# A change to a kernel

A Trainium2 kernel in Tile for eight cores. Each change is traced through the code before it is run; then its result is given, and at the end why.

## The inputs

From the reference program:

~~~python
D_MODEL = 1024
BATCH = 1
SEQ = 512
DEPTH = 1
HEAD_DIM = 64
ROT_DIM = HEAD_DIM // 4
ROPE_THETA = 500000.0
BLOCK = 128
A_Q_HEADS = 16
A_KV_HEADS = 4
A_WINDOW = 128
B_GROUPS = ((128, 1), (512, 4), (2048, 16))
B_NG = len(B_GROUPS)
B_HEADS_PER_GROUP = 4
B_HEADS = B_NG * B_HEADS_PER_GROUP
A_Q_W = A_Q_HEADS * HEAD_DIM
A_KV_W = A_KV_HEADS * HEAD_DIM
B_W = B_HEADS * HEAD_DIM
SPLITS = (A_Q_W, A_Q_W + A_KV_W, A_Q_W + 2 * A_KV_W, A_Q_W + 2 * A_KV_W + B_W, A_Q_W + 2 * A_KV_W + 2 * B_W)
IN_W = A_Q_W + 2 * A_KV_W + 3 * B_W
A_OUT_W = A_Q_W
B_OUT_W = B_HEADS_PER_GROUP * HEAD_DIM
N_BRANCH = 2
D_FF = ((8 * D_MODEL // 3 + 255) // 256) * 256
DN_ALPHA = (2 * DEPTH) ** 0.25
DN_BETA = (8 * DEPTH) ** -0.25
LN_EPS = 1e-5
NEG = -1e30
kernel_name = "hybrid_gated_window_dilated_encoder_layer"
_drawn_inputs = setup_float32
def setup_float32(seed: int = 0) -> dict:
    key = jax.random.key(0)
    ks = jax.random.split(key, 16)
    f32 = jnp.float32
    n = lambda k, shape, sc: jax.random.normal(k, shape, f32) * sc
    x = jax.random.normal(ks[0], (BATCH, SEQ, D_MODEL), f32)
    w_in = n(ks[1], (DEPTH, D_MODEL, IN_W), D_MODEL ** -0.5)
    col_scale = np.ones((IN_W,), np.float32)
    col_scale[SPLITS[1]:SPLITS[2]] = DN_BETA
    col_scale[SPLITS[4]:] = DN_BETA
    w_in = w_in * jnp.asarray(col_scale)
    a_sink = n(ks[2], (DEPTH, A_Q_HEADS), 0.5)
    w_gate = n(ks[3], (DEPTH, D_MODEL, N_BRANCH * D_MODEL), D_MODEL ** -0.5)
    b_gate = n(ks[4], (DEPTH, N_BRANCH * D_MODEL), 0.1)
    w_br_a = n(ks[5], (DEPTH, A_OUT_W, D_MODEL), A_OUT_W ** -0.5)
    w_br_b = n(ks[6], (DEPTH, B_OUT_W, D_MODEL), B_OUT_W ** -0.5)
    w_out = n(ks[7], (DEPTH, D_MODEL, D_MODEL), DN_BETA * D_MODEL ** -0.5)
    ln1_g = 1.0 + n(ks[8], (DEPTH, D_MODEL), 0.02)
    ln1_b = n(ks[9], (DEPTH, D_MODEL), 0.02)
    w_ff_gate = n(ks[10], (DEPTH, D_MODEL, D_FF), D_MODEL ** -0.5)
    w_ff_up = n(ks[11], (DEPTH, D_MODEL, D_FF), D_MODEL ** -0.5)
    w_ff_down = n(ks[12], (DEPTH, D_FF, D_MODEL), DN_BETA * D_FF ** -0.5)
    ln2_g = 1.0 + n(ks[13], (DEPTH, D_MODEL), 0.02)
    ln2_b = n(ks[14], (DEPTH, D_MODEL), 0.02)
    return {"x": x, "w_in": w_in, "a_sink": a_sink, "w_gate": w_gate, "b_gate": b_gate,
            "w_br_a": w_br_a, "w_br_b": w_br_b, "w_out": w_out, "ln1_g": ln1_g, "ln1_b": ln1_b,
            "w_ff_gate": w_ff_gate, "w_ff_up": w_ff_up, "w_ff_down": w_ff_down,
            "ln2_g": ln2_g, "ln2_b": ln2_b}
def setup_float32(seed=0):
    import zlib
    import numpy as np
    out = dict(_drawn_inputs(seed))
    spreads = {}
    factors = {'a_sink': 28.054,
     'w_gate': 5.626,
     'b_gate': 33.163,
     'w_br_a': 2.975,
     'w_br_b': 3.147,
     'ln1_g': 2.879,
     'ln1_b': 2.736,
     'ln2_g': 7.546,
     'ln2_b': 7.888}
    for name, (base, spread) in spreads.items():
        noise = np.random.default_rng([zlib.crc32(name.encode()), seed]).standard_normal(out[name].shape)
        drawn = base * np.exp(spread * noise) if base else spread * noise
        out[name] = __import__('jax').numpy.asarray(drawn.astype(out[name].dtype))
    for name, factor in factors.items():
        out[name] = (out[name] * factor).astype(out[name].dtype)
    return out
def setup_inputs():
    return {k: jnp.asarray(v).astype(jnp.bfloat16) for k, v in setup_float32(0).items()}
~~~

## The kernel

This version passes the check below.

~~~python
import numpy as np
import ml_dtypes
import concourse.bass as bass
from concourse import mybir
BF = mybir.dt.bfloat16
F32 = mybir.dt.float32
AF = mybir.ActivationFunctionType
OP = mybir.AluOpType
AX = mybir.AxisListType
ALL = ("core_a", "core_b", "hbm")
GROUPS = [list(range(8))]
S, D = 512, 1024
ALPHA = 2.0 ** 0.25
EPS = 1e-5
NEG = -1e30
HC = ((0, 128), (256, 96), (128, 128))
ET = mybir.EngineType
ORDER = (
    "PQ RQ RaQ P1 TQ R1 Ra1 P0 EQ T1 P3 R0 Ea1 Ra0 T0 P2 Ea0 Ra3 R3 SA01 R2 Ra2 SA00 T3 Qa0 Ea3 MA01 MA00 XA01 "
    "Q0 XA00 NA01 DA01 NA00 DA00 ZA01 T2 R4 Ra4 Qa1 VA01 Q1 Ea2 ZA00 T4 R5 Ra5 SA11 VA00 SA10 E4 Ea4 O0 MA11 "
    "T5 SA21 W0 Ea5 g00 XA11 E5 MA21 NA11 MA10 XA21 g01 DA11 XA10 NA21 DA21 n00 NA10 SB0 DA10 k00 n01 k01 ZA11 "
    "MB0 ZA21 Gg0 VA11 SA20 VA21 ZA10 MA20 g10 XB0 VA10 NB0 SB1 XA20 DB0 n10 Z0B0 NA20 MB1 Z1B0 DA20 k10 V0B0 "
    "O1 V1B0 ZA20 W1 SA31 VA20 OB0 XB1 g11 MA31 WB0 NB1 XA31 G0 DB1 O2 NA31 n11 Z0B1 DA31 k11 Z1B1 W2 SA30 "
    "V0B1 oB0 YA0 Gg1 MA30 V1B1 XA30 TS NA30 YB0 t10 DA30 ZA31 OB1 t20 ZA30 VA31 WB1 VA30 MX0 O3 m00 m10 W3 "
    "Ko1 WO0 G1 oB1 YA1 r_0 q_0 PM0 YB1 c10 t11 sq0 u_0 t21 ho0 Ko4 MX1 hf0 HT0 m11 e00 e10 m01 Gb0 Ga0 Ko2 "
    "WO1 FE00 r_1 q_1 PM1 FO00 c11 sq1 u_1 FO01 sl00 ho1 hf1 hm00 HT1 FO02 sl01 e01 e11 hm01 Ga1 Gb1 sl02 hm02 "
)
ON_ACT = {"DA00", "DA10", "DA20", "DA31", "W1", "W2", "W3", "WB0"}
EA_DVE = {"Ea0", "Ea2"}
EV_DVE = {("A01", 0), ("A20", 0)}
def input_shard_spec():
    return {
        "w_gate": (None, None, ALL),
        "b_gate": (None, ALL),
        "w_ff_gate": (None, None, ALL),
        "w_ff_up": (None, None, ALL),
        "w_ff_down": (None, ALL, None),
    }
def _tables():
    bf = ml_dtypes.bfloat16
    half = 8
    inv = 500000.0 ** (-np.arange(half, dtype=np.float32) / half)
    ang = np.arange(S, dtype=np.float32)[:, None] * inv[None, :].astype(np.float32)
    c, s = np.cos(ang), np.sin(ang)
    rope = np.concatenate([c, c, -s, s], 1).astype(np.float32)
    rope_nat = rope.reshape(4, 128, 32).transpose(1, 0, 2)
    t_own = lambda p: p + 2 * np.arange(2)[None, :] + 4 * np.arange(128)[:, None]
    rope_own = np.stack([rope[t_own(p)] for p in range(2)])
    q = np.arange(128)[:, None]
    k = np.arange(128)[None, :]
    left = np.where(k >= q, 0.0, NEG)
    right = np.where(k <= q, 0.0, NEG)
    ident = np.eye(128)
    cst = np.concatenate([ident, left, right], 1).astype(bf)
    mb = np.zeros((2, 128, 2, 640), np.float32)
    for par in range(2):
        own = (par + 2 * np.arange(2)[:, None] + 4 * np.arange(128)[None, :])
        for p in range(2):
            t = own[:, 64 * p:64 * p + 64].reshape(128)
            kk = 128 * p + np.arange(384)
            mb[par, :, p, 0:384] = np.where(np.abs(t[:, None] - kk[None, :]) <= 64, 0.0, NEG)
            for e in range(2):
                dt = np.abs(own[e, 64 * p:64 * p + 64][:, None] - own[e][None, :])
                mb[par, e * 64:e * 64 + 64, p, 384:512] = np.where(dt <= 256, 0.0, NEG)
                mb[par, e * 64:e * 64 + 64, p, 512:640] = np.where(dt % 16 == 0, 0.0, NEG)
    mb = mb.reshape(2, 128, 1280).astype(bf)
    m = np.arange(128)
    pair = np.where(m[:, None] % 32 == m[None, :] % 32, 1.0 / D, 0.0).astype(np.float32)
    return rope_nat.reshape(128, 128), rope_own.reshape(2, 128, 64), cst, mb, pair
def kernel(tc, ins, outs):
    nc = tc.nc
    rope_nat_c, rope_own_c, cst_c, mb_c, pair_c = _tables()
    d_rn = nc.inline_tensor(np.ascontiguousarray(rope_nat_c), name="c_rope_nat")
    d_ro = nc.inline_tensor(np.ascontiguousarray(rope_own_c), name="c_rope_own")
    d_cst = nc.inline_tensor(np.ascontiguousarray(cst_c), name="c_cst")
    d_mb = nc.inline_tensor(np.ascontiguousarray(mb_c), name="c_mb")
    d_pair = nc.inline_tensor(np.ascontiguousarray(pair_c), name="c_pair")
    x = ins["x"][0]
    w_in = ins["w_in"][0]
    out = outs[0][0]
    wiv = w_in.rearrange("(j p) c -> p j c", p=128)
    with tc.tile_pool(name="sb", bufs=1) as sb, tc.tile_pool(name="wk", bufs=4) as wk, \
            tc.manual_schedule(engines={ET.PE, ET.Activation, ET.DVE, ET.SP}):
        pid_p = nc.tensor.partition_id()
        pid_g = nc.gpsimd.partition_id()
        cst = sb.tile([128, 384], BF, name="cst")
        ident = cst[:, 0:128]
        nc.sync.dma_start(out=ident, in_=d_cst[:, 0:128])
        xs = [sb.tile([128, 1024], BF, name=f"xs{i}") for i in range(4)]
        for i in range(4):
            nc.sync.dma_start(out=xs[i][:], in_=x[i * 128:(i + 1) * 128, :])
        wa = sb.tile([128, 8, 384], BF, name="wa")
        wo = sb.tile([128, 8, 448], BF, name="wo")
        pid_s = nc.sync.partition_id()
        jj = pid_s // 2
        nc.sync.dma_start(out=wa[:, :, 0:128], in_=wiv[:, :, bass.ds(pid_s * 128, 128)])
        for n, base in enumerate((1024, 2304, 1280, 3072)):
            nc.sync.dma_start(out=wa[:, :, 128 + n * 64:192 + n * 64], in_=wiv[:, :, bass.ds(jj * 64 + base, 64)])
        for n, base in enumerate((1536, 1792, 2048, 2560, 2816, 3328, 3584)):
            nc.sync.dma_start(out=wo[:, :, n * 64:(n + 1) * 64], in_=wiv[:, :, bass.ds(jj * 64 + base, 64)])
        wg = sb.tile([128, 8, 256], BF, name="wg")
        nc.sync.dma_start(out=wg[:], in_=ins["w_gate"][0].rearrange("(j p) c -> p j c", p=128))
        bg = sb.tile([128, 256], BF, name="bg")
        nc.gpsimd.memset(bg[:], 0.0)
        nc.sync.dma_start(out=bg[0:1], in_=ins["b_gate"][:, :])
        mb = sb.tile([128, 2, 640], BF, name="mb")
        nc.sync.dma_start(out=mb[:], in_=d_mb[bass.ds(pid_s % 2, 1)].rearrange("o p (n c) -> p (o n) c", n=2))
        rn = sb.tile([128, 4, 32], F32, name="rn")
        nc.gpsimd.dma_start(out=rn[:], in_=d_rn[:, :].rearrange("p (n c) -> p n c", n=4))
        nc.gpsimd.dma_start(out=cst[:, 128:384], in_=d_cst[:, 128:384])
        ro = sb.tile([128, 2, 32], F32, name="ro")
        par_g = pid_g % 2
        nc.gpsimd.dma_start(out=ro[:], in_=d_ro[bass.ds(par_g, 1)].rearrange("o p (n c) -> p (o n) c", n=2))
        sink = sb.tile([128, 2], BF, name="sink")
        nc.gpsimd.dma_start(
            out=sink[:], in_=ins["a_sink"][0:1, bass.ds(pid_g * 2, 2)].broadcast_to([128, 2]))
        pair = sb.tile([128, 128], F32, name="pair")
        xr = sb.tile([128, 2, 256], BF, name="xr")
        lnp = {nm: sb.tile([128, 256], BF, name=nm) for nm in ("ln1_g", "ln1_b", "ln2_g", "ln2_b")}
        def load_rows():
            for p in range(2):
                nc.sync.dma_start(out=xr[:, p, :],
                                  in_=x[bass.ds(pid_s * 32 + 256 * p, 32), :].rearrange("t (c f) -> c t f", c=4))
            nc.sync.dma_start(out=pair[:], in_=d_pair[:, :])
            for nm, t in lnp.items():
                nc.sync.dma_start(out=t[:],
                                  in_=ins[nm][0:1, :].rearrange("o (c f) -> c o f", c=4).broadcast_to([4, 32, 256]))
        wbb = sb.tile([128, 4, 1024], BF, name="wbb")
        wba = [sb.tile([128, 4, 1024], BF, name=f"wba{i}") for i in range(2)]
        for i in range(2):
            nc.sync.dma_start(out=wba[i][:], in_=ins["w_br_a"][0][i * 512:(i + 1) * 512].rearrange("(j p) c -> p j c", p=128))
        nc.sync.dma_start(out=wbb[0:64], in_=ins["w_br_b"][0].rearrange("(j p) c -> p j c", p=64))
        warm = sb.tile([128, 512], BF, name="warm")
        nc.vector.memset(warm[:], 0.0)
        epst = sb.tile([128, 2], F32, name="epst")
        nc.vector.memset(epst[:, 0:1], 0.0)
        nc.vector.memset(epst[:, 1:2], EPS)
        mhalf = sb.tile([128, 1], F32, name="mhalf")
        nc.vector.memset(mhalf[:], -0.5)
        ones = sb.tile([128, 128], BF, name="ones")
        nc.vector.memset(ones[:], 0.0)
        nc.vector.memset(ones[0:1], 1.0)
        xT = sb.tile([128, 8, 512], BF, name="xT")
        stn = sb.tile([128, 4, 256], BF, name="stn")
        sto = sb.tile([128, 2, 512], BF, name="sto")
        vp = sb.tile([128, 4, 320], BF, name="vp")
        vpB = sb.tile([128, 2, 2, 128], BF, name="vpB")
        nc.vector.memset(sto[:, :, 0:384], 0.0)
        nc.vector.memset(vp[:], 0.0)
        nc.vector.memset(vpB[:], 0.0)
        nc.vector.memset(wbb[64:128], 0.0)
        qaT = sb.tile([128, 2, 512], BF, name="qaT")
        kT = sb.tile([128, 512], BF, name="kT")
        qb0T = sb.tile([128, 2, 128], BF, name="qb0T")
        qbT = sb.tile([128, 2, 2, 2, 128], BF, name="qbT")
        nc.vector.memset(qaT[64:128], 0.0)
        nc.gpsimd.memset(qbT[:], 0.0)
        kbT = sb.tile([128, 2, 128], BF, name="kbT")
        oo = [sb.tile([128, 8, 48], BF, name=f"oo{p}") for p in range(2)]
        rec = [sb.tile([128, 8, 48], BF, name=f"rec{p}") for p in range(2)]
        oBn = [sb.tile([128, 4, 32], BF, name=f"oBn{p}") for p in range(2)]
        gsb = sb.tile([128, 2, 2, 256], BF, name="gsb")
        gtmp = [sb.tile([32, 8, 256], BF, name=f"gtmp{p}") for p in range(2)]
        gq = sb.tile([128, 2, 2, 256], BF, name="gq")
        with tc.tile_pool(name="ps", bufs=2, space=bass.MemoryType.PSUM) as pp:
            NB = {"pj": 2, "S": 3, "PT": 2, "PO": 1}
            def bank(nm="pj", dt=F32, n=512):
                return pp.tile([128, 2048 // (4 if dt == F32 else 2)], dt, name=nm, bufs=NB[nm])
            def keep_warm(n, tag="PO"):
                ps = bank(tag)
                for _ in range(n):
                    nc.tensor.matmul(ps[:], lhsT=warm[:, 0:128], rhs=warm[:], start=True, stop=True)
            keep_warm(8)
            for i in range(4):
                pt = bank(("S", "PT", "S", "PT")[i], dt=BF)
                for k in range(8):
                    nc.tensor.transpose(pt[:, k * 128:(k + 1) * 128], xs[i][:, k * 128:(k + 1) * 128], ident)
                src = pt[:].rearrange("p (k t) -> p k t", k=8)
                dst = xT[:, :, i * 128:(i + 1) * 128]
                nc.vector.tensor_copy(dst[:, 0:4], src[:, 0:4])
                nc.scalar.copy(dst[:, 4:8], src[:, 4:8])
            gps, gth = {}, {}
            dum = wk.tile([128, 2], F32, name="dum")
            def op_g(p, q):
                ps = gps[p, q] = bank("PT")
                lw = xT[:, :, p * 256:(p + 1) * 256].rearrange("p k (m q) -> p k q m", q=2)
                for k in range(8):
                    nc.tensor.matmul(ps[:, 0:256], lhsT=lw[:, k, q], rhs=wg[:, k, :], start=(k == 0), stop=False)
                nc.tensor.matmul(ps[:, 0:256], lhsT=ones[:, :], rhs=bg[:, :], start=False, stop=True)
            def op_n(p, q):
                gth[p, q] = wk.tile([128, 256], F32, name="th", bufs=2)
                nc.scalar.activation(gth[p, q][:], gps[p, q][:, 0:256], AF.Tanh, scale=0.5)
            def op_k(p, q):
                nc.gpsimd.tensor_scalar(gsb[:, p, q], gth[p, q][:], 0.5, 0.5, op0=OP.mult, op1=OP.add)
            def send_g(p):
                with tc.collective(replica_groups=GROUPS, shared_outs=[gtmp[p][:]], sems=1, stream=f"g{p}") as cc:
                    inc = cc.remote_dma_broadcast_einops(gtmp[p][:], gsb[:, p], remote_sem=cc.sems[0],
                                                         rearrange="R (S a) q f -> S (a q) R f")
                    cc.wait_inc(cc.sems[0], inc, acquire=[gtmp[p][:]])
                for cq in range(4):
                    nc.sync.dma_start(out=gq[cq * 32:cq * 32 + 32, p],
                                      in_=gtmp[p][:].rearrange("t (b c) f -> t c b f", b=2)[:, cq])
            def rope(ps, nseg, tab, dests):
                seg = ps[:, 0:nseg * 64].rearrange("p (s d) -> p s d", d=64)
                ta = wk.tile([128, 5, 16], F32, name="ta")
                tb = wk.tile([128, 5, 16], F32, name="tb")
                bc = lambda a, b: tab[:, a:b].unsqueeze(1).broadcast_to([128, nseg, b - a])
                nc.vector.tensor_tensor(ta[:, 0:nseg], seg[:, :, 0:16], bc(0, 16), op=OP.mult)
                nc.vector.tensor_tensor(tb[:, 0:nseg, 0:8], seg[:, :, 8:16], bc(16, 24), op=OP.mult)
                nc.vector.tensor_tensor(tb[:, 0:nseg, 8:16], seg[:, :, 0:8], bc(24, 32), op=OP.mult)
                for sl, dv in dests:
                    nc.vector.tensor_tensor(dv[:, :, 0:16], ta[:, sl], tb[:, sl], op=OP.add)
            def rope_tail(ps, nseg, dests):
                seg = ps[:, 0:nseg * 64].rearrange("p (s d) -> p s d", d=64)
                for sl, dv in dests:
                    nc.scalar.copy(dv[:, :, 16:64], seg[:, sl, 16:64])
            wout = [sb.tile([128, 2, 1024], BF, name=f"wout{i}") for i in range(4)]
            def load_wout(i):
                nc.sync.dma_start(out=wout[i][:], in_=ins["w_out"][0][i * 256:(i + 1) * 256].rearrange("(j p) c -> p j c", p=128))
            load_wout(0)
            load_wout(1)
            load_wout(2)
            wgu = sb.tile([128, 8, 704], BF, name="wgu")
            wfd = sb.tile([128, 3, 1024], BF, name="wfd")
            def load_ff(p):
                if p == 0:
                    nc.gpsimd.tensor_copy(wout[3][0:1, 0, 0:2], oo[0][0:1, 7, 46:48])
                    load_wout(3)
                    load_rows()
                    up = ins["w_ff_up"][0].rearrange("(j p) c -> p j c", p=128)
                    nc.sync.dma_start(out=wgu[:, :, 0:352], in_=ins["w_ff_gate"][0].rearrange("(j p) c -> p j c", p=128))
                    nc.sync.dma_start(out=wgu[:, :, 384:704], in_=up[:, :, 0:320])
                    nc.sync.dma_start(out=wgu[:, :, 352:384], in_=up[:, :, 320:352])
                else:
                    nc.scalar.copy(wfd[0:1, 0, 0:2], rows[1].st[0:1, 0:2])
                    for hc, (o, m) in enumerate(HC):
                        nc.sync.dma_start(out=wfd[0:m, hc, :], in_=ins["w_ff_down"][0][o:o + m])
            pj, tr = {}, {}
            TR = "PT"
            def nat_dests(n):
                return [(slice(0, 2), stn[:, n, 128:256].rearrange("p (h d) -> p h d", d=64))]
            def own_dests(e):
                sv = sto[:, e].rearrange("p (s d) -> p s d", d=64)
                return [(slice(0, 2), sv[:, 1:3]), (slice(2, 5), sv[:, 5:8])]
            def op_PQ():
                ps = pj["q"] = bank()
                for n in range(4):
                    for k in range(8):
                        nc.tensor.matmul(ps[:, n * 128:n * 128 + 128], lhsT=xT[:, k, n * 128:(n + 1) * 128],
                                         rhs=wa[:, k, 0:128], start=(k == 0), stop=(k == 7), skip_group_check=True)
            def op_RQ():
                seg = pj["q"][:].rearrange("p (n s d) -> p n s d", n=4, d=64)
                ta = wk.tile([128, 4, 2, 16], F32, name="taq", bufs=1)
                tb = wk.tile([128, 4, 2, 16], F32, name="tbq", bufs=1)
                bc = lambda a, b: rn[:, :, a:b].unsqueeze(2).broadcast_to([128, 4, 2, b - a])
                nc.vector.tensor_tensor(ta[:], seg[:, :, :, 0:16], bc(0, 16), op=OP.mult)
                nc.vector.tensor_tensor(tb[:, :, :, 0:8], seg[:, :, :, 8:16], bc(16, 24), op=OP.mult)
                nc.vector.tensor_tensor(tb[:, :, :, 8:16], seg[:, :, :, 0:8], bc(24, 32), op=OP.mult)
                dq = stn[:, :, 0:128].rearrange("p n (s d) -> p n s d", d=64)
                nc.vector.tensor_tensor(dq[:, :, :, 0:16], ta[:], tb[:], op=OP.add)
            def op_RaQ():
                nc.scalar.copy(stn[:, :, 0:128].rearrange("p n (s d) -> p n s d", d=64)[:, :, :, 16:64],
                               pj["q"][:].rearrange("p (n s d) -> p n s d", n=4, d=64)[:, :, :, 16:64])
            def op_TQ():
                pt = tr["q"] = bank(TR, dt=BF)
                for n in range(4):
                    nc.tensor.transpose(pt[:, n * 128:(n + 1) * 128], stn[:, n, 0:128], ident)
            def op_EQ():
                for h in range(2):
                    cp(h, qaT[0:64, h], tr["q"][h * 64:h * 64 + 64, 0:512], 0.125)
            def op_P(n):
                ps = pj[n] = bank()
                for k in range(8):
                    nc.tensor.matmul(ps[:, 0:256], lhsT=xT[:, k, n * 128:(n + 1) * 128], rhs=wa[:, k, 128:384],
                                     start=(k == 0), stop=(k == 7))
            def op_R(n):
                if n < 4:
                    rope(pj[n], 2, rn[:, n], nat_dests(n))
                else:
                    rope(pj[n], 5, ro[:, n - 4], own_dests(n - 4))
            def op_Ra(n):
                if n < 4:
                    rope_tail(pj[n], 2, nat_dests(n))
                    nc.scalar.copy(vp[:, n, 64:320].rearrange("p (s d) -> p s d", d=128)[:, :, 0:64],
                                   pj[n][:, 128:256].rearrange("p (s d) -> p s d", d=64))
                else:
                    rope_tail(pj[n], 5, own_dests(n - 4))
                    nc.scalar.copy(vpB[:, n - 4, :, 0:64], pj[n][:, 320:448].rearrange("p (g d) -> p g d", d=64))
            def op_T(n):
                pt = tr[n] = bank(TR, dt=BF)
                if n < 4:
                    nc.tensor.transpose(pt[:, 0:128], stn[:, n, 128:256], ident)
                else:
                    for m in range(4):
                        nc.tensor.transpose(pt[:, m * 128:(m + 1) * 128], sto[:, n - 4, m * 128:(m + 1) * 128], ident)
            def op_E(n):
                act = f"E{n}" in ON_ACT
                e = n - 4
                for h in range(3):
                    dst = qb0T if h == 0 else qbT[:, h - 1, :, e]
                    cp(act, dst[:, :, e * 64:e * 64 + 64],
                       tr[n][:, h * 128:(h + 1) * 128].rearrange("p (q t) -> p q t", q=2), 0.125)
            def op_Ea(n):
                if n < 4:
                    cp(f"Ea{n}" not in EA_DVE, kT[:, n * 128:(n + 1) * 128], tr[n][:, 0:128])
                else:
                    nc.scalar.copy(kbT[:, n - 4], tr[n][:, 384:512])
            par = pid_p % 2
            xo = xT[:].rearrange("q k (v e p) -> q k p e v", e=2, p=2)
            def op_Qa(e):
                pj[4 + e] = bank()
                own_mm(e, 0, 192)
            def op_Q(e):
                own_mm(e, 192, 448)
            def own_mm(e, a, b):
                for k in range(8):
                    nc.tensor.matmul(pj[4 + e][:, a:b], rhs=wo[:, k, a:b], start=(k == 0), stop=(k == 7),
                                     lhsT=xo[:, k, bass.ds(par, 1), e, :].rearrange("q o v -> q (o v)"),
                                     skip_group_check=True)
            class Chain:
                t = None
                def __init__(self):
                    self.pt = {}
            def mk_a(b, h):
                c = Chain()
                lo, hi = max(b - 1, 0), min(b + 1, 3)
                c.nb, c.lo, c.b, c.h = hi - lo + 1, lo, b, h
                c.w = c.nb * 128
                c.kind, c.name = "A", f"A{b}{h}"
                def s():
                    ps = bank("S")
                    w = c.w
                    c.ps = [(ps, w + 1)]
                    nc.tensor.matmul(ps[:, 0:w], lhsT=qaT[:, h, b * 128:(b + 1) * 128],
                                     rhs=kT[:, lo * 128:(hi + 1) * 128], start=True, stop=False, skip_group_check=True)
                    if lo < b:
                        nc.tensor.matmul(ps[:, 0:128], lhsT=ident, rhs=cst[:, 128:256], start=False, stop=False,
                                         skip_group_check=True)
                    if hi > b:
                        nc.tensor.matmul(ps[:, w - 128:w], lhsT=ident, rhs=cst[:, 256:384], start=False, stop=False,
                                         skip_group_check=True)
                    nc.tensor.matmul(ps[:, w:w + 1], lhsT=ident, rhs=sink[:, h:h + 1], start=False, stop=True,
                                     skip_group_check=True)
                c.s = s
                return c
            def mk_b(p):
                c = Chain()
                c.p_, c.nb, c.kind, c.name = p, 5, "B", f"B{p}"
                def s():
                    p0, p1 = bank("S"), bank("S")
                    nc.tensor.matmul(p0[:, 0:384], lhsT=qb0T[:, p], rhs=kT[:, p * 128:p * 128 + 384], start=True,
                                     stop=False)
                    nc.tensor.matmul(p0[:, 0:384], lhsT=ident, rhs=mb[:, p, 0:384], start=False, stop=True)
                    nc.tensor.matmul(p1[:, 0:256], lhsT=ident, rhs=mb[:, p, 384:640], start=True, stop=False,
                                     skip_group_check=True)
                    for g in range(2):
                        for e in range(2):
                            nc.tensor.matmul(p1[:, g * 128:g * 128 + 128], lhsT=qbT[:, g, p, e], rhs=kbT[:, e],
                                             start=False, stop=(g == 1 and e == 1), skip_group_check=True)
                    c.ps = [(p0, 384), (p1, 256)]
                c.s = s
                return c
            def st_max(c):
                c.mx = wk.tile([128, 8], F32, name="mx", bufs=6)
                for i, (ps, w) in enumerate(c.ps):
                    nc.vector.tensor_reduce(c.mx[:, i:i + 1], ps[:, 0:w], axis=AX.X, op=OP.max, negate=True)
                if len(c.ps) == 2:
                    nc.vector.tensor_tensor(c.mx[:, 0:1], c.mx[:, 0:1], c.mx[:, 1:2], op=OP.min)
            def st_exp(c):
                c.p = wk.tile([128, 640], BF, name="pexp", bufs=4)
                o = 0
                for i, (ps, w) in enumerate(c.ps):
                    nc.scalar.activation(c.p[:, o:o + w], ps[:, 0:w], AF.Exp, bias=c.mx[:, 0:1],
                                         accum_out=c.mx[:, 2 + i:3 + i])
                    o += w
            def st_rec(c):
                if len(c.ps) == 2:
                    nc.vector.tensor_tensor(c.mx[:, 2:3], c.mx[:, 2:3], c.mx[:, 3:4], op=OP.add)
                nc.vector.reciprocal(c.mx[:, 4:5], c.mx[:, 2:3])
            def st_dg(c):
                c.dg = wk.tile([128, 128], BF, name="dg")
                cp("D" + c.name in ON_ACT, c.dg[:], ident, c.mx[:, 4:5])
            def st_pt(c, g):
                n = c.nb if c.kind == "A" else 3 - g
                pt = c.pt[g] = bank("PT")
                for m in range(n):
                    nc.tensor.matmul(pt[:, m * 128:(m + 1) * 128], lhsT=c.p[:, (3 * g + m) * 128:(3 * g + m + 1) * 128],
                                     rhs=c.dg[:], start=True, stop=True)
            def st_ev(c, g):
                if c.t is None:
                    c.t = wk.tile([128, 5, 128], BF, name="ptT", bufs=4)
                n = c.nb if c.kind == "A" else 3 - g
                sv = c.pt[g][:, 0:n * 128].rearrange("p (m q) -> p m q", q=128)
                if (c.name, g) in EV_DVE:
                    nc.vector.tensor_copy(c.t[:, 3 * g:3 * g + n], sv)
                else:
                    nc.scalar.copy(c.t[:, 3 * g:3 * g + n], sv)
            def st_pv(c, prev):
                po = c.po = bank("PO")
                if c.kind == "A":
                    for d in (prev, c):
                        for m in range(d.nb):
                            nc.tensor.matmul(po[:, 0:128], lhsT=vp[:, d.lo + m, 64 - 64 * d.h:192 - 64 * d.h],
                                             rhs=d.t[:, m], start=(d.h == 0 and m == 0),
                                             stop=(d.h == 1 and m == d.nb - 1))
                else:
                    for m in range(3):
                        nc.tensor.matmul(po[:, 0:128], lhsT=vp[:, c.p_ + m, 192:320], rhs=c.t[:, m], start=(m == 0),
                                         stop=False, skip_group_check=True)
                    for g in range(2):
                        for e in range(2):
                            nc.tensor.matmul(po[:, e * 64:e * 64 + 64], lhsT=vpB[:, e, g],
                                             rhs=c.t[:, 3 + g, e * 64:e * 64 + 64], start=False, stop=(g == 1),
                                             skip_group_check=True)
            def cp(act, out, in_, scale=None):
                if act:
                    nc.scalar.activation(out, in_, AF.Copy, scale=1.0 if scale is None else scale)
                elif scale is None:
                    nc.vector.tensor_copy(out, in_)
                else:
                    nc.vector.tensor_scalar(out, in_, scale, None, op0=OP.mult)
            def st_oe(c, act):
                if c.kind == "A":
                    p, g = c.b // 2, c.b % 2
                    cp(act, oo[p][:, g * 4:g * 4 + 4, 0:32], c.po[:, 0:128].rearrange("p (s t) -> p s t", t=32))
                else:
                    cp(act, oo[c.p_][:, :, 32:48].rearrange("d s (v e) -> d s e v", e=2),
                       c.po[:, 0:128].rearrange("d (e s v) -> d s e v", e=2, s=8))
            def send_o(p):
                with tc.collective(replica_groups=GROUPS, shared_outs=[rec[p][:]], sems=1, stream=f"o{p}") as cc:
                    inc = cc.remote_dma_broadcast_einops(rec[p][:], oo[p][:], remote_sem=cc.sems[0],
                                                         rearrange="R p S t -> S p R t")
                    cc.wait_inc(cc.sems[0], inc, acquire=[rec[p][:]])
            hmine = [[sb.tile([128, 4, 32], BF, name=f"hmine{p}{h}") for h in range(2)] for p in range(2)]
            hall = [[sb.tile([128, 8, 4, 32], BF, name=f"hall{p}{h}") for h in range(2)] for p in range(2)]
            h1f = sb.tile([128, 2, 256], F32, name="h1f")
            class Row:
                pass
            def rn_r(c, res, y):
                c.st = wk.tile([128, 8], F32, name="st")
                c.r = wk.tile([128, 256], F32, name="lnr", bufs=2)
                nc.vector.scalar_tensor_tensor(c.r[:], res, ALPHA, y, op0=OP.mult, op1=OP.add, accum_out=c.st[:, 0:1])
            def rn_sq(c):
                sq = wk.tile([128, 256], F32, name="lnsq", bufs=2)
                nc.scalar.activation(sq[:], c.r[:], AF.Square, accum_out=c.st[:, 1:2])
            def rn_pm(c, pm):
                c.pm = pm
                nc.tensor.matmul(pm[:, 0:2], lhsT=pair[:], rhs=c.st[:, 0:2], start=True, stop=True)
            def rn_c1(c):
                nc.vector.tensor_tensor(c.st[:, 2:4], c.pm[:, 0:2], epst[:], op=OP.add)
                nc.vector.scalar_tensor_tensor(c.st[:, 4:5], c.st[:, 2:3], c.st[:, 2:3], c.st[:, 3:4], op0=OP.mult,
                                               op1=OP.subtract, reverse1=True)
            def rn_rstd(c):
                nc.gpsimd.tensor_tensor(c.st[:, 6:7], c.st[:, 4:5], mhalf[:], op=OP.pow)
            def rn_u(c, g):
                c.u = wk.tile([128, 256], F32, name="lnu", bufs=2)
                nc.vector.scalar_tensor_tensor(c.u[:], c.r[:], c.st[:, 2:3], g[:], op0=OP.subtract, op1=OP.mult)
            def rn_sum(c, res, y):
                rn_r(c, res, y)
                rn_sq(c)
            def rn_stat(c, pm, g):
                rn_pm(c, pm)
                rn_c1(c)
                rn_rstd(c)
                rn_u(c, g)
            def rn_out(c, b, o):
                nc.vector.scalar_tensor_tensor(o, c.u[:], c.st[:, 6:7], b[:], op0=OP.mult, op1=OP.add)
            rows = [Row(), Row()]
            def op_oB(p, c):
                nc.vector.tensor_copy(oBn[p][:].rearrange("d j (i q) -> d j i q", q=2),
                                      rec[p][:, :, 32:48].rearrange("d (j q) i -> d j i q", q=2))
            def op_YA(p, c):
                c.ya = bank()
                for k in range(8):
                    for cq in range(4):
                        nc.tensor.matmul(c.ya[cq * 32:cq * 32 + 32, 0:256], lhsT=rec[p][:, k, 0:32],
                                         rhs=wba[k // 4][:, k % 4, cq * 256:(cq + 1) * 256],
                                         start=(k == 0), stop=(k == 7), tile_position=(0, cq * 32))
            def op_YB(p, c):
                c.yb = bank()
                for k in range(4):
                    for cq in range(4):
                        nc.tensor.matmul(c.yb[cq * 32:cq * 32 + 32, 0:256], lhsT=oBn[p][:, k, :],
                                         rhs=wbb[:, k, cq * 256:(cq + 1) * 256], start=(k == 0), stop=(k == 3),
                                         tile_position=(0, cq * 32))
            def op_t1(p, c):
                c.t1 = wk.tile([128, 256], BF, name="t1", bufs=2)
                nc.vector.tensor_tensor(c.t1[:], gq[:, p, 0], c.ya[:, 0:256], op=OP.mult)
            def op_t2(p, c):
                c.t2 = wk.tile([128, 256], BF, name="t2", bufs=2)
                nc.vector.tensor_tensor(c.t2[:], gq[:, p, 1], c.yb[:, 0:256], op=OP.mult)
            def op_MX(p, c):
                c.mx = bank("PT")
                c.mT = wk.tile([128, 2, 4, 32], BF, name="mT", bufs=2)
                for t, s0, s1 in ((c.t1, True, False), (c.t2, False, True)):
                    for h in range(2):
                        nc.tensor.matmul(c.mx[:, h * 128:(h + 1) * 128], lhsT=t[:, h * 128:(h + 1) * 128], rhs=ident,
                                         start=s0 and h == 0, stop=s1, skip_group_check=True)
            def op_m0(p, c):
                nc.vector.tensor_copy(c.mT[:, 0], c.mx[:, 0:128].rearrange("p (h t) -> p h t", h=4))
            def op_m1(p, c):
                nc.scalar.copy(c.mT[:, 1], c.mx[:, 128:256].rearrange("p (h t) -> p h t", h=4))
            def op_WO(p, c):
                c.py = bank("S")
                for k in range(8):
                    for cq in range(4):
                        nc.tensor.matmul(c.py[cq * 32:cq * 32 + 32, 0:256], lhsT=c.mT[:, k % 2, k // 2, :],
                                         rhs=wout[k // 2][:, k % 2, cq * 256:(cq + 1) * 256],
                                         start=(k == 0), stop=(k == 7), tile_position=(0, cq * 32))
            def op_r_(p, c):
                rn_r(c, xr[:, p], c.py[:, 0:256])
            def op_q_(p, c):
                rn_sq(c)
                if p == 1:
                    load_ff(1)
            def op_PM(p, c):
                rn_pm(c, bank("S"))
            def op_c1(p, c):
                rn_c1(c)
            def op_sq(p, c):
                rn_rstd(c)
            def op_u_(p, c):
                rn_u(c, lnp["ln1_g"])
            def op_ho(p, c):
                c.h1b = wk.tile([128, 256], BF, name="h1b", bufs=2)
                rn_out(c, lnp["ln1_b"], c.h1b[:])
            def op_HT(p, c):
                c.ht = bank("S", dt=BF)
                for h in range(2):
                    nc.tensor.transpose(c.ht[:, h * 128:(h + 1) * 128], c.h1b[:, h * 128:(h + 1) * 128], ident)
            def op_e0(p, c):
                nc.vector.tensor_copy(hmine[p][0][:],
                                      c.ht[:, 0:128].rearrange("p (k t) -> p k t", k=4))
            def op_e1(p, c):
                nc.scalar.copy(hmine[p][1][:],
                               c.ht[:, 128:256].rearrange("p (k t) -> p k t", k=4))
            F3 = {"oB": op_oB, "YA": op_YA, "YB": op_YB, "t1": op_t1, "t2": op_t2, "MX": op_MX, "m0": op_m0,
                  "m1": op_m1, "WO": op_WO, "r_": op_r_, "q_": op_q_, "PM": op_PM, "c1": op_c1, "sq": op_sq,
                  "u_": op_u_, "ho": op_ho, "HT": op_HT, "e0": op_e0, "e1": op_e1}
            def send_h(p, h):
                with tc.collective(replica_groups=GROUPS, shared_outs=[hall[p][h][:]], sems=1, stream=f"h{p}{h}") as cc:
                    inc = cc.remote_dma_broadcast_einops(hall[p][h][:], hmine[p][h][:], remote_sem=cc.sems[0],
                                                         repeat="R p c t -> S p R c t")
                    cc.wait_inc(cc.sems[0], inc, acquire=[hall[p][h][:]])
            hid = [sb.tile([128, 3, 256], BF, name=f"hid{p}") for p in range(2)]
            pf = [sb.tile([128, 2, 1024], BF, name=f"pf{p}") for p in range(2)]
            rs = [sb.tile([128, 8, 256], BF, name=f"rs{p}") for p in range(2)]
            ot = [sb.tile([128, 256], BF, name=f"ot{p}") for p in range(2)]
            oall = [[sb.tile([128, 8, 256], BF, name=f"oall{p}{i}") for i in range(2)] for p in range(2)]
            acc, sgt = {}, {}
            def ff1_mm(p, hc, hs):
                o, m = HC[hc]
                if hs[0] == 0:
                    acc[p, hc] = (bank("S"), bank())
                for i, ps in enumerate(acc[p, hc]):
                    for h in hs:
                        for k in range(4):
                            flags = dict(start=(h == 0 and k == 0), stop=(h == 1 and k == 3))
                            if i == 0 or m == 128:
                                f = o + 384 * i
                                nc.tensor.matmul(ps[:, 0:256], lhsT=wgu[:, 2 * k + h, f:f + 128],
                                                 rhs=hall[p][h][:, :, k, :], **flags)
                            else:
                                for t in range(2):
                                    nc.tensor.matmul(ps[t * 64:t * 64 + 64, 0:128], lhsT=wgu[:, 2 * k + h, 640:704],
                                                     rhs=hall[p][h][:, 4 * t:4 * t + 4, k, :],
                                                     tile_position=(0, t * 64), **flags)
            def ff1_sl(p, hc):
                m = HC[hc][1]
                sgt[p, hc] = wk.tile([128, 256], BF, name="sg", bufs=2)
                nc.scalar.activation(sgt[p, hc][0:m], acc[p, hc][0][0:m, 0:256], AF.Silu)
            def ff1_hm(p, hc):
                sg, (x_, y) = sgt[p, hc], acc[p, hc]
                if HC[hc][1] == 128:
                    nc.vector.tensor_tensor(hid[p][:, hc], sg[:], y[:, 0:256], op=OP.mult)
                    return
                for t in range(2):
                    nc.vector.tensor_tensor(hid[p][0:64, hc, t * 128:t * 128 + 128], sg[0:64, t * 128:t * 128 + 128],
                                            y[t * 64:t * 64 + 64, 0:128], op=OP.mult)
                nc.vector.tensor_tensor(hid[p][64:96, hc], sg[64:96], x_[96:128, 0:256], op=OP.mult)
            def ff1(p, hc):
                ff1_mm(p, hc, (0, 1))
                ff1_sl(p, hc)
                ff1_hm(p, hc)
            def ff2(p, nh):
                pss = [bank(("PT", "S")[nh]) for _ in range(2)]
                for hc, (o, m) in enumerate(HC):
                    lw = hid[p][0:m, hc].rearrange("p (m q) -> p q m", q=2)
                    for q in range(2):
                        nc.tensor.matmul(pss[q][:], lhsT=lw[:, q], rhs=wfd[0:m, hc, nh * 512:(nh + 1) * 512],
                                         start=(hc == 0), stop=(hc == 2))
                nc.vector.tensor_copy(pf[p][:, 0, nh * 512:(nh + 1) * 512], pss[0][:])
                nc.scalar.copy(pf[p][:, 1, nh * 512:(nh + 1) * 512], pss[1][:])
            def ff2q(p, cq, tag):
                for q in range(2):
                    ps = bank(tag)
                    for hc, (o, m) in enumerate(HC):
                        lw = hid[p][0:m, hc].rearrange("p (m q) -> p q m", q=2)
                        nc.tensor.matmul(ps[:, 0:256], lhsT=lw[:, q], rhs=wfd[0:m, hc, cq * 256:(cq + 1) * 256],
                                         start=(hc == 0), stop=(hc == 2))
                    (nc.vector.tensor_copy, nc.scalar.copy)[q](pf[p][:, q, cq * 256:(cq + 1) * 256], ps[:, 0:256])
            def send_f(p):
                with tc.collective(replica_groups=GROUPS, shared_outs=[rs[p][:]], sems=1, stream=f"r{p}") as cc:
                    inc = 0
                    for cq in range(4):
                        inc += cc.remote_dma_broadcast_einops(
                            rs[p][cq * 32:cq * 32 + 32], pf[p][:, :, cq * 256:(cq + 1) * 256], remote_sem=cc.sems[0],
                            rearrange="R (S a) q f -> S (a q) R f")
                    cc.wait_inc(cc.sems[0], inc, acquire=[rs[p][:]])
            def ln2_sum(p):
                c = rows2[p]
                ps = bank("PO")
                for r_ in range(8):
                    nc.tensor.matmul(ps[:, 0:256], lhsT=ident, rhs=rs[p][:, r_, :], start=(r_ == 0), stop=(r_ == 7))
                rn_sum(c, h1f[:, p], ps[:, 0:256])
            rows2 = [Row(), Row()]
            ysum = sb.tile([128, 256], F32, name="ysum")
            def ln2_part(p, a, b):
                nc.vector.tensor_reduce(ysum[:, a:b], rs[p][:, :, a:b].rearrange("p r c -> p c r"), axis=AX.X, op=OP.add)
            def ln2_out(p, c):
                rn_out(c, lnp["ln2_b"], ot[p][:])
                for i in range(2):
                    hv = slice(i * 64, i * 64 + 64)
                    with tc.collective(replica_groups=GROUPS, shared_outs=[oall[p][i][hv]], sems=1,
                                       stream=f"f{p}{i}") as cc:
                        inc = cc.remote_dma_broadcast_einops(oall[p][i][hv], ot[p][hv], remote_sem=cc.sems[0],
                                                             repeat="R p f -> S p R f")
                        cc.wait_inc(cc.sems[0], inc, acquire=[oall[p][i][hv]])
            def store(p):
                for cq in range(4):
                    eng = nc.sync if cq % 2 == 0 or p == 0 else nc.scalar
                    eng.dma_start(
                        out=out[256 * p:256 * p + 256, cq * 256:(cq + 1) * 256].rearrange("(r l) f -> l r f", r=8),
                        in_=oall[p][cq // 2][cq * 32:cq * 32 + 32])
            ch = {c.name: c for c in [mk_a(b, h) for b in range(4) for h in range(2)] + [mk_b(e) for e in range(2)]}
            for o in ORDER.split():
                if o[:2] in F3:
                    p = int(o[2])
                    F3[o[:2]](p, rows[p])
                elif o[:2] in ("FE", "FO"):
                    p, hc = int(o[2]), int(o[3])
                    ff1_mm(p, hc, (0,) if o[1] == "E" else (1,) if hc == 0 else (0, 1))
                elif o[:2] == "sl":
                    ff1_sl(int(o[2]), int(o[3]))
                elif o[:2] == "hm":
                    ff1_hm(int(o[2]), int(o[3]))
                elif o[:2] == "hf":
                    rn_out(rows[int(o[2])], lnp["ln1_b"], h1f[:, int(o[2])])
                elif o[:2] in ("Ga", "Gb"):
                    send_h(int(o[2]), "ab".index(o[1]))
                elif o[:2] == "Gg":
                    send_g(int(o[2]))
                elif o[0] in "gnk":
                    {"g": op_g, "n": op_n, "k": op_k}[o[0]](int(o[1]), int(o[2]))
                elif o[0] == "G":
                    send_o(int(o[1]))
                    if o == "G0":
                        load_ff(0)
                elif o[-1] == "Q":
                    {"PQ": op_PQ, "RQ": op_RQ, "RaQ": op_RaQ, "TQ": op_TQ, "EQ": op_EQ}[o]()
                elif o == "TS":
                    nc.scalar.activation(dum[:], epst[:], AF.Silu)
                elif o[0] == "K":
                    keep_warm(int(o[2:]), "pj" if o[1] == "j" else "PO")
                elif o[1:] in ch and o[0] != "O" and o[0] != "W":
                    c = ch[o[1:]]
                    {"S": lambda c: c.s(), "M": st_max, "X": st_exp, "N": st_rec, "D": st_dg,
                     "Z": lambda c: st_pt(c, 0), "V": lambda c: st_ev(c, 0)}[o[0]](c)
                elif o[0] in "ZV":
                    (st_pt if o[0] == "Z" else st_ev)(ch[o[2:]], int(o[1]))
                elif o[0] in "OW":
                    c = ch[o[1:]] if o[1] == "B" else ch[f"A{o[1]}1"]
                    if o[0] == "O":
                        st_pv(c, None if c.kind == "B" else ch[f"A{o[1]}0"])
                    else:
                        st_oe(c, o in ON_ACT)
                else:
                    n = int(o[-1])
                    {"P": op_P, "Q": op_Q, "Qa": op_Qa, "R": op_R, "Ra": op_Ra, "T": op_T, "E": op_E, "Ea": op_Ea}[o[:-1]](n)
            ff1(1, 0)
            ff2(0, 0)
            ff2(0, 1)
            send_f(0)
            ff1(1, 1)
            ln2_part(0, 0, 128)
            ff1(1, 2)
            ln2_part(0, 128, 256)
            ff2(1, 0)
            c0, c1 = rows2
            rn_sum(c0, h1f[:, 0], ysum[:])
            ff2q(1, 2, "S")
            ff2q(1, 3, "pj")
            send_f(1)
            rn_stat(c0, bank("PO"), lnp["ln2_g"])
            ln2_out(0, c0)
            keep_warm(4)
            ln2_sum(1)
            rn_stat(c1, bank("PO"), lnp["ln2_g"])
            ln2_out(1, c1)
            store(0)
            store(1)
~~~

## The check

Each version is built for the chip and then run in the instruction-level simulator with its race detector on. The run must end, and the outputs must be finite and agree with the reference within bounds. A version can fail by a data race, a semaphore race, a deadlock, NaN or inf, wrong values, a read of memory that it has not written, or a refusal by the build. The simulator fills memory that was never written with NaN and refuses most reads of bytes that still belong to an earlier tile. Tile gives a tile its slot at its first write; tiles of one tag take their slots in the order in which the code first writes them, while other ready work may be reordered; a deadlock over slots is found when the kernel is built.

## Change 1, to the kernel above

~~~diff
--- before.py
+++ after.py
@@ -16,18 +16,19 @@
 HC = ((0, 128), (256, 96), (128, 128))
 ET = mybir.EngineType
 ORDER = (
-    "PQ RQ RaQ P1 TQ R1 Ra1 P0 EQ T1 P3 R0 Ea1 Ra0 T0 P2 Ea0 Ra3 R3 SA01 R2 Ra2 SA00 T3 Qa0 Ea3 MA01 MA00 XA01 "
-    "Q0 XA00 NA01 DA01 NA00 DA00 ZA01 T2 R4 Ra4 Qa1 VA01 Q1 Ea2 ZA00 T4 R5 Ra5 SA11 VA00 SA10 E4 Ea4 O0 MA11 "
-    "T5 SA21 W0 Ea5 g00 XA11 E5 MA21 NA11 MA10 XA21 g01 DA11 XA10 NA21 DA21 n00 NA10 SB0 DA10 k00 n01 k01 ZA11 "
-    "MB0 ZA21 Gg0 VA11 SA20 VA21 ZA10 MA20 g10 XB0 VA10 NB0 SB1 XA20 DB0 n10 Z0B0 NA20 MB1 Z1B0 DA20 k10 V0B0 "
-    "O1 V1B0 ZA20 W1 SA31 VA20 OB0 XB1 g11 MA31 WB0 NB1 XA31 G0 DB1 O2 NA31 n11 Z0B1 DA31 k11 Z1B1 W2 SA30 "
-    "V0B1 oB0 YA0 Gg1 MA30 V1B1 XA30 TS NA30 YB0 t10 DA30 ZA31 OB1 t20 ZA30 VA31 WB1 VA30 MX0 O3 m00 m10 W3 "
-    "Ko1 WO0 G1 oB1 YA1 r_0 q_0 PM0 YB1 c10 t11 sq0 u_0 t21 ho0 Ko4 MX1 hf0 HT0 m11 e00 e10 m01 Gb0 Ga0 Ko2 "
-    "WO1 FE00 r_1 q_1 PM1 FO00 c11 sq1 u_1 FO01 sl00 ho1 hf1 hm00 HT1 FO02 sl01 e01 e11 hm01 Ga1 Gb1 sl02 hm02 "
+    "PQ RQ RaQ P2 P1 R2 Ra2 T2 P0 Ea2 Ra1 R1 T1 Qa0 Ea1 Ra0 R0 TQ Qa1 EQ Q0 T0 Q1 R4 Ea0 Ra4 SA00 R5 Ra5 T4 "
+    "SA01 E4 P3 MA00 Ea4 MA01 XA00 T5 Ra3 NA00 DA00 SA11 XA01 R3 ZA00 SA10 VA00 NA01 g00 MA11 Ea5 DA01 E5 MA10 "
+    "XA11 T3 ZA01 XA10 Ea3 SB0 VA01 NA10 n00 NA11 DA10 k00 DA11 O0 MB0 ZA10 W0 ZA11 VA10 SA20 g01 VA11 XB0 "
+    "MA20 XA20 SB1 NB0 DB0 n01 NA20 k01 DA20 Z1B0 Z0B0 MB1 V1B0 O1 Gg0 V0B0 ZA20 SA21 VA20 W1 g10 MA21 XB1 "
+    "XA21 OB0 NB1 SA30 WB0 g11 NA21 DB1 MA30 G0 DA21 XA30 n10 NA30 SA31 DA30 Z1B1 k10 oB0 n11 YA0 MA31 V1B1 "
+    "k11 XA31 Gg1 TS NA31 DA31 Z0B1 t10 ZA21 YB0 VA21 V0B1 O2 t20 ZA30 MX0 W2 VA30 OB1 m00 m10 ZA31 WO0 WB1 "
+    "VA31 O3 r_0 W3 q_0 G1 PM0 c10 sq0 oB1 Ko2 YA1 u_0 hf0 ho0 YB1 t11 HT0 t21 e10 e00 Gb0 Ko2 MX1 Ga0 m01 m11 "
+    "Ko2 WO1 FE00 r_1 q_1 PM1 FO00 c11 sq1 u_1 FO01 sl00 ho1 hf1 hm00 HT1 FO02 e11 e01 sl01 Gb1 Ga1 hm01 sl02 "
+    "hm02 "
 )
-ON_ACT = {"DA00", "DA10", "DA20", "DA31", "W1", "W2", "W3", "WB0"}
-EA_DVE = {"Ea0", "Ea2"}
-EV_DVE = {("A01", 0), ("A20", 0)}
+ON_ACT = {"DA01", "DA10", "DA20", "DA21", "DA30", "DB1", "E4", "E5", "W0", "W2", "W3", "WB0"}
+EA_DVE = {"Ea1", "Ea2", "Ea3"}
+EV_DVE = {("A01", 0), ("A11", 0), ("A21", 0)}
 def input_shard_spec():
     return {
         "w_gate": (None, None, ALL),
@@ -118,13 +119,14 @@
         xr = sb.tile([128, 2, 256], BF, name="xr")
         lnp = {nm: sb.tile([128, 256], BF, name=nm) for nm in ("ln1_g", "ln1_b", "ln2_g", "ln2_b")}
         def load_rows():
+            nc.gpsimd.tensor_copy(xr[0:1, 0, 0:2], stn[0:1, 0, 128:130])
             for p in range(2):
-                nc.sync.dma_start(out=xr[:, p, :],
-                                  in_=x[bass.ds(pid_s * 32 + 256 * p, 32), :].rearrange("t (c f) -> c t f", c=4))
-            nc.sync.dma_start(out=pair[:], in_=d_pair[:, :])
+                nc.gpsimd.dma_start(out=xr[:, p, :],
+                                    in_=x[bass.ds(pid_g * 32 + 256 * p, 32), :].rearrange("t (c f) -> c t f", c=4))
+            nc.gpsimd.dma_start(out=pair[:], in_=d_pair[:, :])
             for nm, t in lnp.items():
-                nc.sync.dma_start(out=t[:],
-                                  in_=ins[nm][0:1, :].rearrange("o (c f) -> c o f", c=4).broadcast_to([4, 32, 256]))
+                nc.gpsimd.dma_start(out=t[:],
+                                    in_=ins[nm][0:1, :].rearrange("o (c f) -> c o f", c=4).broadcast_to([4, 32, 256]))
         wbb = sb.tile([128, 4, 1024], BF, name="wbb")
         wba = [sb.tile([128, 4, 1024], BF, name=f"wba{i}") for i in range(2)]
         for i in range(2):
@@ -216,7 +218,7 @@
                     nc.scalar.copy(dv[:, :, 16:64], seg[:, sl, 16:64])
             wout = [sb.tile([128, 2, 1024], BF, name=f"wout{i}") for i in range(4)]
             def load_wout(i):
-                nc.sync.dma_start(out=wout[i][:], in_=ins["w_out"][0][i * 256:(i + 1) * 256].rearrange("(j p) c -> p j c", p=128))
+                (nc.gpsimd if i == 3 else nc.sync).dma_start(out=wout[i][:], in_=ins["w_out"][0][i * 256:(i + 1) * 256].rearrange("(j p) c -> p j c", p=128))
             load_wout(0)
             load_wout(1)
             load_wout(2)
@@ -224,13 +226,10 @@
             wfd = sb.tile([128, 3, 1024], BF, name="wfd")
             def load_ff(p):
                 if p == 0:
-                    nc.gpsimd.tensor_copy(wout[3][0:1, 0, 0:2], oo[0][0:1, 7, 46:48])
-                    load_wout(3)
-                    load_rows()
                     up = ins["w_ff_up"][0].rearrange("(j p) c -> p j c", p=128)
-                    nc.sync.dma_start(out=wgu[:, :, 0:352], in_=ins["w_ff_gate"][0].rearrange("(j p) c -> p j c", p=128))
-                    nc.sync.dma_start(out=wgu[:, :, 384:704], in_=up[:, :, 0:320])
-                    nc.sync.dma_start(out=wgu[:, :, 352:384], in_=up[:, :, 320:352])
+                    nc.gpsimd.dma_start(out=wgu[:, :, 0:352], in_=ins["w_ff_gate"][0].rearrange("(j p) c -> p j c", p=128))
+                    nc.gpsimd.dma_start(out=wgu[:, :, 384:704], in_=up[:, :, 0:320])
+                    nc.gpsimd.dma_start(out=wgu[:, :, 352:384], in_=up[:, :, 320:352])
                 else:
                     nc.scalar.copy(wfd[0:1, 0, 0:2], rows[1].st[0:1, 0:2])
                     for hc, (o, m) in enumerate(HC):
@@ -650,12 +649,14 @@
                     send_h(int(o[2]), "ab".index(o[1]))
                 elif o[:2] == "Gg":
                     send_g(int(o[2]))
+                    if o == "Gg1":
+                        load_ff(0)
                 elif o[0] in "gnk":
                     {"g": op_g, "n": op_n, "k": op_k}[o[0]](int(o[1]), int(o[2]))
                 elif o[0] == "G":
                     send_o(int(o[1]))
                     if o == "G0":
-                        load_ff(0)
+                        load_wout(3)
                 elif o[-1] == "Q":
                     {"PQ": op_PQ, "RQ": op_RQ, "RaQ": op_RaQ, "TQ": op_TQ, "EQ": op_EQ}[o]()
                 elif o == "TS":
@@ -676,6 +677,10 @@
                         st_oe(c, o in ON_ACT)
                 else:
                     n = int(o[-1])
+                    if o == "Ra0":
+                        op_Ra(0)
+                        load_rows()
+                        continue
                     {"P": op_P, "Q": op_Q, "Qa": op_Qa, "R": op_R, "Ra": op_Ra, "T": op_T, "E": op_E, "Ea": op_Ea}[o[:-1]](n)
             ff1(1, 0)
             ff2(0, 0)
~~~

### Trace

1. The diff, hunk by hunk.
   - `ORDER`: a new emission sequence for PE, ACT, DVE and SP. It touches PSUM tags `pj` (2), `S` (3), `PT` (2), `PO` (1), and the `wk` tags `mx`, `pexp`, `dg`, `ptT`, `th`.
   - `ON_ACT`, `EA_DVE`, `EV_DVE`: engine choice for the D, E, W, Ea and V copies.
   - `load_rows`: its six DMAs move from `nc.sync` to `nc.gpsimd`, and a Pool copy `xr[0:1, 0, 0:2] <- stn[0:1, 0, 128:130]` is put in front.
   - `load_wout`: index 3 goes to `nc.gpsimd`.
   - `load_ff(0)`: loses the copy from `oo[0]`, `load_wout(3)` and `load_rows()`; its `wgu` DMAs go to `nc.gpsimd`.
   - Dispatcher: `Gg1` calls `load_ff(0)`, `G0` calls `load_wout(3)`, and `Ra0` calls `op_Ra(0)` then `load_rows()`.

2. `pj`, two slots. P1 follows RQ and RaQ; P0 follows R2 and Ra2; Qa0 follows Ra1 and R1; Qa1 follows Ra0 and R0; P3 follows Q0, R4 and Ra4; YA0 follows R5 and Ra5; YB0 follows R3 and Ra3. YA1 follows t10 and YB1 follows t20. Each slot has its last reader earlier in the string, so this tag closes.

3. `PT`, two slots. T2/Ea2, T1/Ea1, TQ/EQ, T0/Ea0, T4 (E4, Ea4) and T5 come in legal turns. At `ZA00 SA10 VA00 NA01 g00`, T5 is live and ZA00 has been freed by VA00. `T3` comes after Ea5 and E5. Then `ZA01` is emitted while g00 (until `n00`) and T3 (until `Ea3`) are both live, and `Ea3` is later in the string. Is that a cycle? `"Ea3"` is in `EA_DVE`, so it is on DVE and needs only T3, which PE issues before ZA01. The DVE work ahead of it (MA11, MA10) needs SA11 and SA10, also earlier on PE. PE waits for DVE, and DVE does not wait for ZA01: no cycle.

4. More of `PT`: ZA10 and ZA11 come after VA01 and n00; g01 after VA10; Z1B0 and Z0B0 after VA11 and n01; ZA20 after V1B0 and V0B0; g10 and g11 after VA20; Z1B1 after n10; Z0B1 after n11; ZA21 after V1B1; ZA31 after VA30. These close.

5. `S` and `PO`. SB0 takes two banks after XA00, XA01, XA11 and XA10. SA20 is the third. SB1 follows XB0 and XA20, and SA21 is then the third. SA30 follows XB1 and XA21. `PO` alternates O0/W0, O1/W1, OB0/WB0, O2/W2, OB1/WB1, O3/W3, then `Ko2`. Both close.

6. `wk` tags. `pexp` peaks with XB1, XA21, XA30 and XA31: four, with bufs=4. `dg` peaks with DB1, DA21, DA30 and DA31: four of four. `ptT` peaks at three. `th` never has more than two live. All fit.

7. Operands of the reordered stages. SA00 needs kT blocks 0 and 1: Ea0 and Ea1 precede it. SA11 needs Ea2, which precedes. SA20 and SB1 need Ea3, which precedes. SB0 needs E4, E5, Ea4 and Ea5, all earlier. R4 follows Q0 and R5 follows Q1. G0 follows W0, W1 and WB0; G1 follows W2, W3 and WB1; Gg0 and Gg1 follow their k stages.

8. Engine legality. `E4` and `E5` on ACT use `cp(True, ..., 0.125)`, a PSUM read and an SBUF write. DVE copies for Ea and V read PSUM. The Trainium skill's PSUM page lets both engines read any dtype there. The new Pool copy touches only SBUF (`xr`, `stn`), so the ban on GpSimd in PSUM is not met.

9. The moved DMAs. They load plain bf16 or fp32 with no cast. `xr`, `pair` and `lnp` are loaded at Ra0, far before r_0, PM0 and u_0. `pid_g` is the Pool engine's own partition id, as the `sink` load uses it. `wout[3]` at G0 precedes WO0, and `wgu` at Gg1 precedes FE00. Tile orders the data.

10. The new gate: who writes `stn[0:1, 0, 128:130]` before it is read? The writers of `stn` are:
   - `op_RQ` and `op_RaQ`: columns 0:128 only.
   - `nat_dests(n)`: `stn[:, n, 128:256]` with `d=64`, written in two parts.
   - `rope` (op R): `dv[:, :, 0:16]`, hence columns 128:144 and 192:208.
   - `rope_tail` (op Ra): `dv[:, :, 16:64]`, hence columns 144:192 and 208:256.

   Columns 128 and 129 of block n=0 are therefore written by `R0` alone. No memset covers `stn`; the memsets name `sto`, `vp`, `vpB`, `wbb`, `qaT` and `qbT`.

11. Where does `R0` stand? The new string reads `Qa0 Ea1 Ra0 R0 TQ`. The dispatcher at `Ra0` runs `op_Ra(0)` and then `load_rows()`, whose first line reads `stn[0:1, 0, 128:130]`. By then R2 has filled n=2 and R1 has filled n=1; for n=0 only columns 144:192 and 208:256 come from Ra0, besides 0:128 from the Q stage. The read is recorded ahead of R0's write.

12. Could scheduling rescue it? Pool is outside the `manual_schedule` set and may move, but the copy was traced before R0, so R0's later write of those bytes is a write after a read and must wait for the copy. The read comes first on every schedule. In the earlier string, `R0 Ea1 Ra0` had R0 ahead of Ra0; the swap exposes the columns.

13. Does the NaN travel on? The copied pair lands in `xr[0:1, 0, 0:2]`, and the DMA into `xr[:, 0, :]` overwrites it before r_0. The output would not carry it, so the symptom is the read of unwritten bytes itself.

14. Weighing. Slots, wk tags, operand order and the moved loads close. One fault stands, certain on every schedule: the gate in `load_rows()` reads two elements of `stn` that only `R0`, emitted next, writes. The forecast is a refusal of an uninitialised read early in the run.

Verdict before the run: it reads memory that it has not written, or goes out of bounds (chance of passing: 4 in 100).

### Result

The version read memory that it had not written, or went out of bounds.

~~~text
concourse.bass_interp.WorkerFailure: Worker process crashed during simulation: 1 (exit code 1), 2 (exit code 1), 3 (exit code 1), 4 (exit code 1), 5 (exit code 1), 6 (exit code 1), 7 (exit code 1), 8 (exit code 1)
Worker 1 raised RuntimeError: Attempt to read data for sbuf tensor stn_169 (id: 33) accessed memory that's uninitialized
(The other workers' errors are in this exception's `raised`, and on stderr.)
~~~

## Trying a fix

Steps 10 and 11 found it: `stn_169` in the message is the tile `stn`, and the gate in `load_rows()` reads columns 128 and 129 before `R0`. A repair that keeps the gate at `Ra0` needs bytes already written there; columns 144 and 145 keep both the gate and its place in `ORDER`.

~~~diff
--- before.py
+++ after.py
@@ -120,5 +120,5 @@
         lnp = {nm: sb.tile([128, 256], BF, name=nm) for nm in ("ln1_g", "ln1_b", "ln2_g", "ln2_b")}
         def load_rows():
-            nc.gpsimd.tensor_copy(xr[0:1, 0, 0:2], stn[0:1, 0, 128:130])
+            nc.gpsimd.tensor_copy(xr[0:1, 0, 0:2], stn[0:1, 0, 144:146])
             for p in range(2):
                 nc.gpsimd.dma_start(out=xr[:, p, :],
~~~

`rope_tail` writes columns 144:192 of block 0 on all partitions at `Ra0`, traced just before `load_rows()`, so the gate reads written bytes and waits for that copy. It takes the same two elements' worth of space and no new slot. The remaining risk is a second fault hidden by the early stop, in the long reordering or the loads moved to Pool; the slot counts of `PT`, `S` and `pj` close, so passing is likely. Chance of passing: 88 in 100.

The patched version passed the check.

The run confirms that reading `stn[0:1, 0, 144:146]` clears the refusal and that no second fault was hidden behind it; the patched version was not run on a chip. The patch cures the fault: the copy reads bytes that `Ra0` has just written and must wait for that write. It gives up no part of the change. Calling `load_rows()` after `R0` would be another place to mend; that was not run.

## Why change 1 failed

By the check's description, a version can fail by a read of memory that it has not written; here the Pool copy's read of never-written bytes is refused, whatever becomes of the value. Before the change `load_rows()` read nothing of `stn`. Its loads stood behind a copy from `oo[0][0:1, 7, 46:48]`, which `WB0` writes earlier in `ORDER` than `G0`.

On a chip the two stray elements would be overwritten by the DMA into `xr[:, 0, :]` before `r_0` reads them, so the values would not change (not run).

The trace in hindsight. The forecast was right by the right cause. Steps 10 and 11 decided it, and steps 12 and 13 also hold.

Step 1 is false at "its six DMAs": `load_rows` issues seven, two for `xr`, one for `pair` and four for the names in `lnp`. The verdict does not rest on that count.

Step 10's list of memsets is incomplete: `bg`, `warm`, `epst`, `mhalf` and `ones` are also set. None of them is `stn`, so its conclusion holds.

The patched version keeps the same `ORDER`, so its pass bears out the conclusion of steps 2 to 6 that the slots close.

To carry over. When a dummy copy is added to delay a DMA, find the writes that together cover the bytes it reads and check that the new emission order places them before the copy; writes to other bytes of the same tile do not count.
